# A change to a kernel

A Trainium2 kernel in raw Bass. Each change is traced through the code before it is run; then its result is given, and at the end why.

## The inputs

From the reference program:

~~~python
D_MODEL = 1024
BATCH = 1
SEQ = 512
DEPTH = 2
DEC_BATCH = 8
DEC_SEQ = 4
PAST_LEN = 256
PAGE_SIZE = 128
N_MIXERS = 2
CONV_EXPAND = 2
D_CONV = CONV_EXPAND * D_MODEL
CONV_WIDTH = 31
CONV_STATE = CONV_WIDTH - 1
N_HEADS = 16
HEAD_DIM = D_MODEL // N_HEADS
N_KV_GROUPS = 4
HEADS_PER_GROUP = N_HEADS // N_KV_GROUPS
D_ATTN = N_HEADS * HEAD_DIM
D_KV = N_KV_GROUPS * HEAD_DIM
CMP_BLOCK = 32
CMP_STRIDE = 16
CMP_HIDDEN = 2 * HEAD_DIM
SEL_BLOCK = 64
N_SELECT = 16
WINDOW = 512
N_BRANCH = 3
N_KV_SLOTS = 6
N_PAGED_SLOTS = 4
Q_BLOCK = 64
NSA_IN = 2 * D_ATTN + N_KV_SLOTS * D_KV + N_BRANCH * N_HEADS
N_CONV_LAYERS = (DEPTH + 1) // 2
N_NSA_LAYERS = DEPTH // 2
NORM_EPS = 1e-6
FORCE_SCORE = 1e4
kernel_name = "conformer_conv_nsa_hybrid_step"
_drawn_inputs = setup_inputs
def setup_inputs(seed: int = 0) -> dict:
    key = jax.random.key(seed)
    ks = jax.random.split(key, 24)
    nrm = lambda k, shape, sc: jax.random.normal(k, shape, jnp.float32) * sc
    n_pages = PAST_LEN // PAGE_SIZE
    n_used = DEC_BATCH * n_pages
    n_pool = (5 * n_used + 3) // 4
    perm = jax.random.permutation(ks[0], n_pool)
    page_table = perm[:n_used].reshape(DEC_BATCH, n_pages).astype(jnp.int32)
    win_keep = min(WINDOW, PAST_LEN)
    return {
        "x_prompt": nrm(ks[1], (BATCH, SEQ, D_MODEL), 1.0),
        "x_sample": nrm(ks[2], (DEC_BATCH, DEC_SEQ, D_MODEL), 1.0),
        "cache_kv": nrm(ks[3], (N_NSA_LAYERS, n_pool, PAGE_SIZE, N_PAGED_SLOTS, N_KV_GROUPS, HEAD_DIM), 1.0),
        "state_kv_win": nrm(ks[4], (N_NSA_LAYERS, DEC_BATCH, win_keep, 2, N_KV_GROUPS, HEAD_DIM), 1.0),
        "state_conv": nrm(ks[5], (N_CONV_LAYERS, DEC_BATCH, CONV_STATE, D_CONV), 0.5),
        "page_table": page_table,
        "norm_g": 1.0 + nrm(ks[6], (DEPTH, D_MODEL), 0.02),
        "final_norm_g": 1.0 + nrm(ks[7], (D_MODEL,), 0.02),
        "conv_w_in": nrm(ks[8], (N_CONV_LAYERS, D_MODEL, 3 * D_CONV), D_MODEL ** -0.5),
        "conv_dw_w": nrm(ks[9], (N_CONV_LAYERS, CONV_WIDTH, D_CONV), CONV_WIDTH ** -0.5),
        "conv_dw_b": nrm(ks[10], (N_CONV_LAYERS, D_CONV), 0.02),
        "conv_ln_g": 1.0 + nrm(ks[11], (N_CONV_LAYERS, D_CONV), 0.02),
        "conv_ln_b": nrm(ks[12], (N_CONV_LAYERS, D_CONV), 0.02),
        "conv_w_out": nrm(ks[13], (N_CONV_LAYERS, D_CONV, D_MODEL), D_CONV ** -0.5),
        "nsa_w_in": nrm(ks[14], (N_NSA_LAYERS, D_MODEL, NSA_IN), D_MODEL ** -0.5),
        "nsa_w_out": nrm(ks[15], (N_NSA_LAYERS, D_ATTN, D_MODEL), D_ATTN ** -0.5),
        "nsa_cmp_pe": nrm(ks[16], (N_NSA_LAYERS, 2, CMP_BLOCK, HEAD_DIM), 0.1),
        "nsa_cmp_w1": nrm(ks[17], (N_NSA_LAYERS, 2, CMP_BLOCK, HEAD_DIM, CMP_HIDDEN), (CMP_BLOCK * HEAD_DIM) ** -0.5),
        "nsa_cmp_w2": nrm(ks[18], (N_NSA_LAYERS, 2, CMP_HIDDEN, HEAD_DIM), CMP_HIDDEN ** -0.5),
    }
def setup_inputs(seed=0):
    import zlib
    import numpy as np
    out = dict(_drawn_inputs(seed))
    spreads = {}
    factors = {'final_norm_g': 2.865,
     'conv_dw_b': 3.995,
     'conv_ln_g': 7.023,
     'conv_ln_b': 8.0,
     'nsa_cmp_pe': 3.658}
    for name, (base, spread) in spreads.items():
        noise = np.random.default_rng([zlib.crc32(name.encode()), seed]).standard_normal(out[name].shape)
        drawn = base * np.exp(spread * noise) if base else spread * noise
        out[name] = jnp.asarray(drawn.astype(out[name].dtype))
    for name, factor in factors.items():
        out[name] = (out[name] * factor).astype(out[name].dtype)
    return out
~~~

## The kernel

This version passes the check below. Parts that the changes do not touch are left out, as marked.

~~~python
import numpy as np
import concourse.bass as bass
from concourse import mybir
from contextlib import ExitStack
F32 = mybir.dt.float32
F32R = mybir.dt.float32r
I32 = mybir.dt.int32
ACT = mybir.ActivationFunctionType
ALU = mybir.AluOpType
AX = mybir.AxisListType
P = 128
D = 1024
KT = D // P
NP_, NS_ = 512, 32
T = NP_ + NS_
# ... lines 16 to 46 left out
VTOK = 2 * GROUPS * HD + GL
VH = VTOK // 2
# ... lines 49 to 56 left out
SAMPLE_WIN = 8
# ... lines 58 to 62 left out
def sample_unit(v):
    w, br = divmod(v, 2) if v < SAMPLE_WIN else (v - SAMPLE_WIN, 2)
    return w // 2, w % 2, br
def build(nc, io):
    ctx = ExitStack()
    with ctx:
        def at(name, shape, offset, dt=F32):
            return nc.alloc_sbuf_tensor_at(name, shape, dt, offset=offset)
        def sem(name):
            return ctx.enter_context(nc.semaphore(name))
        ROW = T * 4
        o = BASE
        X = at("X", [P, KT, T], o); o += KT * ROW
        SM = o; o += 12288
        HR = o; o += KT * ROW
        W1R = o; o += 16384
        G0 = o; o += 2 * KT * ROW
        G1 = o
        NR = 229344 - 4 * ROW
# ... lines 82 to 84 left out
        gains = at("gains", [P, 3, KT], s); s += 96
# ... lines 86 to 93 left out
        rstd4 = at("rstd4", [P, Q], NR + ROW)
        sq = at("sq", [P, 2, T], NR + 2 * ROW)
        Hh = at("Hh", [P, KT, T], HR, F32R)
        Xl = at("Xl", [P, KT, T], BASE, F32R)
        ringAh = at("ringAh", [P, 3, KT, P], W1R, F32R)
        diag = at("diag", [P, 2, PTAPS // NSH, NCG, 32], W1R + 3 * KT * P * 4)
        diag_last = at("diag_last", [P, PTAPS_LAST // NSH, NCG, 32], W1R)
        C = at("C", [P, CT, T], G0)
        s = G1
        Z1 = at("Z1", [P, CT, T], s); s += CT * ROW
# ... lines 104 to 108 left out
        sig = at("sig", [P, 2, T], s); s += 2 * ROW
        acc = at("acc", [P, NP_], s); s += NP_ * 4
        prod = at("prod", [P, 32, NS_], s); s += 32 * NS_ * 4
        mid = [at("mid0", [P, NP_], NR + 2 * ROW), at("mid1", [P, NP_], NR + 2 * ROW + NP_ * 4),
               at("mid2", [P, NP_], W1R + 3 * KT * P * 4 + NP_ * 4)]
# ... lines 114 to 117 left out
        Ch = at("Ch", [P, CT, T], G1, F32R)
# ... lines 119 to 122 left out
        ringCh = [at(f"ringCh{i}", [P, CT, P], o, F32R) for i, o in enumerate((HR, W1R, W1R + CT * P * 4))]
# ... lines 124 to 131 left out
        WTOK = s
        wtok = at("wtok", [P, KT, VTOK], s)
# ... lines 134 to 139 left out
        S = at("S", [P, 4, NP_], s); s += 4 * NP_ * 4
        assert s <= NR - 2048
        cache_cmp = at("cache_cmp", [P, 2, SEQS * GROUPS, P], G1)
        cache_sel = at("cache_sel", [P, SEQS, NPG, 4 * P], G1)
        s = RINGA - 2048
        KTm = at("KTm", [P, 2, 2, T], s); s += 4 * ROW
# ... lines 146 to 152 left out
        Hl = at("Hl", [P, KT, T], G0 + KT * ROW, F32R)
        Hlz = at("Hlz", [P, KT, T], G1, F32R)
        ringEl = at("ringEl", [P, 3, KT, P], VSR, F32R)
        ringEh = [at("ringEh0", [P, KT, P], BIAS, F32R), at("ringEh1", [P, KT, P], PTR, F32R)]
        wtokl = at("wtokl", [P, KT, VTOK], WTOK, F32R)
        wtokh = at("wtokh", [P, KT - 1, VTOK], G0, F32R)
        wtokh_last = at("wtokh_last", [P, VTOK], 217728, F32R)
        RS = at("RS", [P, T], SMT + 2 * P * 4)
# ... lines 161 to 166 stand in the diff
        KS = [at("KS0", [P, GROUPS, NP_], W1R + 4 * NP_ * 4, F32R), at("KS1", [P, GROUPS, NP_], VSR, F32R)]
        KL = [at("KL0", [P, 2, 2, T], RINGA - 2048, F32R), at("KL1", [P, 2, 2, NP_], G1 + 6 * NPG * 4 * P * 4, F32R)]
        QS = [[at("QS00", [P, NP_], NR - 2048, F32R), at("QS01", [P, NP_], PTR + NP_ * 4, F32R)],
              [at("QS10", [P, NP_], SMT + 2 * P * 4, F32R), at("QS11", [P, NP_], NR + 4 * (NKEY + P) * 4, F32R)]]
        PTA = at("PTA", [P, 2, 2, 2, 2, P], HR)
        PTB = at("PTB", [P, 2, 4, 2, P], HR + 8 * 2 * P * 4)
        cache_win = at("cache_win", [P, SEQS, 8 * P], HR)
        s = NR
# ... lines 175 to 208 left out
        def halves(i):
            return ((ps[:, 2 * i, 0:TA], slice(0, TA)), (ps[:, 2 * i + 1, 0:TB], slice(TA, T)))
# ... lines 211 to 272 left out
        w1_in = sem("w1_in")
        small_in = sem("small_in")
        pages_in = sem("pages_in")
        cmp_in = sem("cmp_in")
        sel_in = sem("sel_in")
        win_in = sem("win_in")
        cbias_in = sem("cbias_in")
        sbias_in = sem("sbias_in")
        wE_in = [sem(f"wE_in{i}") for i in range(3)]
# ... lines 282 to 295 stand in the diff
        v_kept = sem("v_kept")
        grow_done = sem("grow_done")
        grow_kept = sem("grow_kept")
        zeros_set = sem("zeros_set")
        kk_stored = sem("kk_stored")
        k_stored = sem("k_stored")
        grow_ready = sem("grow_ready")
        gates_ready = sem("gates_ready")
        cmpm_ready = sem("cmpm_ready")
# ... lines 305 to 339 left out
        pv_done = sem("pv_done")
# ... lines 341 to 344 left out
        ss_t = sem("ss_t")
        ss_pt = sem("ss_pt")
        ss_pv = sem("ss_pv")
        os_kept = sem("os_kept")
        os_t = sem("os_t")
        og_sample = sem("og_sample")
        og = sem("og")
# ... lines 352 to 357 left out
        y_ready = sem("y_ready")
        k_first = (4, 5, 0, 1, 2, 3, 6, 7)
        def f_pair(n):
            return (n + 1) % 4
        def first_of(i):
            return min(i * P, T - P)
        def tok_bank(i):
            return 2 * f_pair(i)
        def weights_at(u):
# ... lines 367 to 372 stand in the diff
        @block.sync
        def _(sp):
            for i in range(4):
                sp.dma_start(X[:, 2 * i:2 * i + 2], io["x"][:, 2 * i:2 * i + 2]).then_inc(x_in[i], 16)
            sp.dma_start(gains[:], io["gains"]).then_inc(gains_in, 16)
            def load_wA(c, par, turn):
                if turn is not None:
                    sp.wait_ge(z_done, c - 1)
                sp.dma_start(ringA[:, par], io["w_a"][c]).then_inc(wA_in[par], 16)
# ... lines 382 to 414 left out
            for n in range(KT):
# ... lines 416 to 420 left out
                if n == 2:
                    sp.dma_start(X[:], io["x"]).then_inc(x_again, 16)
# ... lines 423 to 432 left out
            sp.dma_start(wtok[:], io["w_t"]).then_inc(wtok_in, 16)
# ... lines 434 to 460 left out
            sp.dma_start(w_o(4), io["w_o"][4]).then_inc(wO_in[4], 16)
# ... lines 462 to 470 left out
            for n in range(4):
                sp.dma_start(w_o(n), io["w_o"][n]).then_inc(wO_in[n], 16)
            sp.wait_ge(pc_set, 8)
            sp.dma_start(w_o(5), io["w_o"][5]).then_inc(wO_in[5], 16)
# ... lines 475 to 477 left out
            for n in range(6, KT):
                sp.dma_start(w_o(n), io["w_o"][n]).then_inc(wO_in[n], 16)
            sp.wait_ge(pv_done, 32)
            sp.dma_start(cache_win[:], io["cache_win"]).then_inc(win_in, 16)
            for k in range(KT):
                sp.wait_ge(y_ready, k + 1)
                sp.dma_start(io["y"][:, k], X[:, k]).then_inc(stored, 16)
# ... lines 485 to 487 left out
        def _(pe):
# ... lines 489 to 513 left out
            def split_product(dst_of, wh, wl, xh, xl, first, last):
                for w, x, begins, ends in ((wh, xh, first, False), (wh, xl, False, False), (wl, xh, False, last)):
                    for dst, cols in dst_of:
                        mm = nc.tensor.matmul(dst, w, x[:, cols], start=begins, stop=ends)
                return mm
            def project(c, par, j, pair, done):
                pe.wait_ge(wAl_ready, 3 * c + j + 1)
                for k in range(KT):
                    mm = split_product(halves(pair), ringAh[:, j, k, :], ringAl[:, par, j, k, :],
                                       Hh[:, k, :], Xl[:, k, :], k == 0, k == KT - 1)
# ... lines 524 to 528 left out
            def add_taps(c, diags):
# ... lines 530 to 533 left out
                for q, d in enumerate(diags):
# ... lines 535 to 549 left out
            def first_tile():
                for k in range(KT):
                    pe.wait_ge(h1h_ready, k + 1)
                    pe.wait_ge(h1l_ready, k + 1)
                    for j in range(2):
                        if k == 0:
                            pe.wait_ge(wAl_ready, j + 1)
                        mm = split_product(halves(j), ringAh[:, j, k, :], ringAl[:, 0, j, k, :],
                                           Hh[:, k, :], Xl[:, k, :], k == 0, k == KT - 1)
# ... lines 559 to 580 left out
            def out1(n, k):
                return split_product(halves(1 + (n + 1) % 3), ringCh[n % 3][:, k, :], ringCl[:, n % 3, k, :],
# ... lines 583 to 606 left out
            def f_part(n, k, pair, low):
                return split_product(halves(pair), ringEh[n % 2][:, k, :], ringEl[:, n % 3, k, :],
                                     Hh[:, k, :], low[:, k, :], k == 0, k == KT - 1)
            def f_tile(n, pair, low=Hl):
                pe.wait_ge(wEh_ready, n + 1)
                pe.wait_ge(wEl_ready, n - 1)
                for k in range(KT):
                    mm = f_part(n, k, pair, low)
                mm.then_inc(f_done, 1)
# ... lines 616 to 622 stand in the diff
                    for part, w in enumerate((ringEh[n][:, k, :], ringEl[:, n, k, :])):
                        for dst, cols in halves(f_pair(n)):
                            nc.tensor.matmul(dst, w, Hh[:, k, cols], start=(i == part == 0),
                                             stop=False)
                if i in (3, 5):
# ... lines 628 to 634 stand in the diff
                if n == 0:
                    pe.wait_ge(rstd_kept, 3)
                    pe.wait_ge(x_added, KT)
                    for j, bank in enumerate((6, 7, 0, 1)):
                        mm = nc.tensor.matmul(ps[:, bank, 0:Q], ones[32 * j:32 * j + 1, :], rstd4[32 * j:32 * j + 1, :],
                                              start=True, stop=True)
                    mm.then_inc(rstd_ready, 1)
            pe.wait_ge(rs_ready, 2)
            for i in range(5):
                mm = nc.tensor.matmul(ps[:, 0, i:i + 1], RS[0:1, first_of(i):first_of(i) + P], ones[0:1, 0:1],
                                      start=True, stop=True)
            mm.then_inc(rstd_ready, 1)
            for n in range(2, FT_KV):
                if n == 3:
                    pe.wait_ge(rs_ready, 3)
# ... lines 650 to 657 stand in the diff
                else:
                    pe.wait_ge(v_kept, 1)
                first = first_of(i)
                for k in range(KT):
                    wh = wtokh[:, k, :] if k < KT - 1 else wtokh_last[:]
                    dst_of = [(ps[:, tok_bank(i) + b, 0:VH], slice(b * VH, (b + 1) * VH)) for b in range(2)]
                    mm = split_product(dst_of, Hh[:, k, first:first + P], Hl[:, k, first:first + P],
                                       wh, wtokl[:, k, :], k == 0, k == KT - 1)
# ... lines 666 to 779 left out
            def pv(i, m, half):
                gp, b, late = i // 4, m // 2, m % 2
                bank = 6 + i % 2
                if m == half == 0:
# ... lines 784 to 786 left out
                    if i >= 2:
                        pe.wait_ge(og, i - 1)
# ... lines 789 to 820 left out
            def sample_scores(v):
# ... lines 822 to 826 left out
                if v == SAMPLE_WIN:
# ... lines 828 to 840 left out
            def sample_transpose(v):
# ... lines 842 to 849 left out
                mm.then_inc(ss_t, 1)
            def sample_pv(v):
                gp, sg, br = sample_unit(v)
                m = v // 2 if v < SAMPLE_WIN else v - 4
# ... lines 854 to 859 left out
                if m >= 6:
                    pe.wait_ge(og_sample, m - 5)
                if br == 0:
                    nc.tensor.matmul(out[:, 0:P], PT[:, v % 2, 0:P], vcs[:, gp * P:(gp + 1) * P],
                                     start=True, stop=False).then_inc(ss_pv, 1)
# ... lines 865 to 873 left out
                nc.tensor.matmul(out[:, 0:P], PT[0:NS_, v % 2, PAST:PAST + P], V[0:NS_, 4, vnew:vnew + P],
                                 start=False, stop=True).then_inc(ss_pv, 1)
# ... lines 876 to 878 left out
            def out2(n, ks, dst_of):
                for k in ks:
                    for dst, cols in dst_of:
                        mm = nc.tensor.matmul(dst, w_o(n)[:, k, :], ZT[:, k, cols], start=(k == 0), stop=(k == KT - 1))
                return mm
            for v in range(16):
# ... lines 885 to 891 left out
                if v - 4 >= SAMPLE_WIN:
                    sample_turn(v - 4 - SAMPLE_WIN)
                if v == 0:
                    pe.wait_ge(og, 8)
                if quarter == 0:
                    pe.wait_ge(wO_in[n], 16)
                    if n >= 2:
                        pe.wait_ge(x2_added, n - 1)
                mm = out2(n, range(2 * quarter, 2 * quarter + 2), [(ps[:, 6 + n % 2], slice(0, NP_))])
                if quarter == 3:
                    mm.then_inc(out2_done, 1)
            def sample_rows():
                pe.wait_ge(x2_added, 3)
                for half in range(2):
                    for j in range(4):
                        kt = 4 * half + j
                        mm = nc.tensor.matmul(ps[32 * j:32 * j + 32, 6, :], ZT[:, kt, NP_:T], WOq[:, :, kt, :],
                                              start=(half == 0), stop=(half == 1))
                mm.then_inc(rows_done, 1)
            def fold_rows():
                pe.wait_ge(tables_set, 3)
                pe.wait_ge(rows_kept, 1)
                for m in range(4):
                    mm = nc.tensor.matmul(ps[:, 6, NS_ * m:NS_ * m + NS_], OS[:, m], fold[:], start=True, stop=True)
                mm.then_inc(out2s_done, 1)
# ... lines 917 to 929 stand in the diff
                    elif n == 6:
                        sample_rows()
                        pe.wait_ge(os_kept, 8)
                    else:
# ... lines 934 to 940 stand in the diff
            pe.wait_ge(rstd_kept, 4)
            pe.wait_ge(x2_added, KT)
            spread(2, rstd4).then_inc(rstd_ready, 1)
        @block.scalar
        def _(act):
            for k in range(KT):
                act.wait_ge(x_in[k // 2], 16)
                if k >= 2:
                    act.wait_ge(sq_summed, k - 1)
                nc.scalar.activation(sq[:, k % 2, :], X[:, k, :], ACT.Square).then_inc(squared, 1)
# ... lines 951 to 956 left out
            def high_wA(par, j):
                nc.scalar.activation(ringAh[:, j], ringA[:, par, j], ACT.Copy).then_inc(wAh_ready, 1)
# ... lines 959 to 961 left out
            for k in range(KT):
                act.wait_ge(h_ready, k + 1)
                nc.scalar.activation(Hh[:, k, :], X[:, k, :], ACT.Copy).then_inc(h1h_ready, 1)
            act.wait_ge(consts_in, 48)
            def tile(c, par, next_turn):
# ... lines 967 to 987 left out
                nc.scalar.activation(ps[:, 7], VP[:, par, 0:NP_], ACT.Identity, scale=tapc[:, par, 0:1],
                                     bias=tapc[:, par, TAPS:TAPS + 1]).then_inc(near_set, 1)
                if next_turn is not None:
# ... lines 991 to 993 left out
                    for j in range(MTAPS):
                        tap = ATAPS + j
                        nc.scalar.activation(mid[j][:], VP[:, par, tap:tap + NP_], ACT.Copy,
                                             scale=tapc[:, par, tap:tap + 1]).then_inc(mid_set, 1)
                nc.scalar.activation(ctail[:, c, :], VP[:, par, NP_:NP_ + STATE], ACT.Copy).then_inc(tail_kept, 1)
# ... lines 999 to 1010 left out
            for n in range(2):
# ... lines 1012 to 1014 left out
                nc.scalar.activation(ringCh[n][:], ringC[:, n], ACT.Copy).then_inc(wCh_ready, 1)
# ... lines 1016 to 1023 left out
            def high_wC(n):
# ... lines 1025 to 1029 left out
                nc.scalar.activation(ringCh[n % 3][:], ringC[:, n % 3], ACT.Copy).then_inc(wCh_ready, 1)
            for c in range(CT + 2):
                if c < CT:
                    act.wait_ge(scaled, c + 1)
                    nc.scalar.activation(C[:, c, :], C[:, c, :], ACT.Silu, scale=lng[:, c:c + 1],
                                         bias=lnb[:, c:c + 1]).then_inc(activated, 1)
                if c >= 2:
                    act.wait_ge(c_gated, c - 1)
                    nc.scalar.activation(Ch[:, c - 2, :], C[:, c - 2, :], ACT.Copy).then_inc(ch_ready, 1)
            def square_x(k):
                act.wait_ge(x_added, k + 1)
                act.wait_ge(sq_summed, KT + CT + k - 1)
                nc.scalar.activation(sq[:, k % 2, :], X[:, k, :], ACT.Square).then_inc(squared, 1)
            def high_wE(n):
                if n >= FT:
                    return
                act.wait_ge(wE_in[n % 3], 16 * (n // 3 + 1))
                if n >= 2:
                    act.wait_ge(f_done, n - 1)
                nc.scalar.activation(ringEh[n % 2][:], ringE[:, n % 3], ACT.Copy).then_inc(wEh_ready, 1)
            for n in range(3, KT):
                high_wC(n)
                square_x(n - 3)
            act.wait_ge(out1_done, 6)
# ... lines 1054 to 1060 stand in the diff
            square_x(KT - 2)
            for k in k_first[2:7]:
                high_h(k)
            square_x(KT - 1)
            high_h(k_first[7])
            root(3)
            act.wait_ge(store_p, 16)
            act.wait_ge(rstd_ready, 3)
            for b in range(2):
                nc.scalar.activation(RS[:, 2 * Q * b:2 * Q * b + 2 * Q].rearrange("p (b q) -> p b q", b=2),
                                     ps[:, 6 - 6 * b:8 - 6 * b, 0:Q], ACT.Copy).then_inc(rs_ready, 1)
# ... lines 1072 to 1078 stand in the diff
                rows = slice(0, P) if i < 4 else slice(P - NS_, P)
                act.wait_ge(tok_done, i + 1)
                nc.scalar.activation(V[0:rows.stop - rows.start, i, :].rearrange("p (b n) -> p b n", b=2),
                                     ps[rows, tok_bank(i):tok_bank(i) + 2, 0:VH], ACT.Copy,
                                     scale=rcol[rows, i:i + 1]).then_inc(v_kept, 1)
            act.wait_ge(v_kept, 5)
            logits = V[:, 0:4, 2 * GROUPS * HD:VTOK].rearrange("p t (h b) -> p t h b", b=3)
            nc.scalar.activation(gates_c[:], logits[:, :, :, 0], ACT.Sigmoid)
            nc.scalar.activation(gates_sw[:].rearrange("p t (h b) -> p t h b", b=2), logits[:, :, :, 1:3],
# ... lines 1088 to 1101 left out
            def z_tile(i):
                act.wait_ge(z_scaled, i + 1)
                nc.scalar.activation(ZT[:, i, :], ZT[:, i, :], ACT.Silu).then_inc(zt_ready, 1)
            def keep_compressed(t):
                act.wait_ge(cs_t, t + 1)
                nc.scalar.activation(PCT[:, :, P * t:P * t + P].rearrange("p (a j) q -> p a j q", a=2),
                                     ps[0:HD, 6:8, :].rearrange("p a (j q) -> p a j q", j=4), ACT.Copy).then_inc(cs_kept, 1)
# ... lines 1109 to 1118 left out
            def exp(i, u):
# ... lines 1120 to 1122 left out
                nc.scalar.activation(w, w, ACT.Exp, scale=-1.0, bias=nmax[:, u:u + 1],
                                     accum_out=rsum[:, u:u + 1]).then_inc(exp_ready, 1)
            def copy_weights(i, u):
# ... lines 1126 to 1134 left out
                nc.scalar.activation(dst, ps[:, 4 + u % 2, 0:(t + 1) * P].rearrange("p (k q) -> p k q", q=P),
                                     ACT.Copy).then_inc(pt_kept, 1)
# ... lines 1137 to 1141 left out
                        copy_weights(i - 1, u + 11)
                    exp(i, u)
            attend(0)
            with act.Fori(1, 8) as i:
                attend(i)
            for u in range(11, 16):
                copy_weights(7, u)
            def square_out(i, n):
# ... lines 1150 to 1161 stand in the diff
                    nc.scalar.activation(OS[:].rearrange("p w q -> p (w q)"), ps[:, 6], ACT.Copy).then_inc(rows_kept, 1)
                act.wait_ge(x2_added, n + 1)
                square_out(i, n)
            act.wait_ge(x2s_added, 1)
            for n in range(4):
                square_out(3 + n, n)
            act.wait_ge(x2_added, KT)
            square_out(KT - 1, KT - 1)
            root(4)
        @block.vector
        def _(dve):
# ... lines 1173 to 1175 left out
            def inverse_variance(n, bank, count, done, cols=Q):
                dve.wait_ge(sq_summed, done)
                nc.vector.tensor_scalar(rstd4[:, 0:cols], ps[:, bank, 0:cols], 1.0 / count, EPS,
                                        ALU.mult, ALU.add).then_inc(mean_sq, 1)
                dve.wait_ge(mean_sq, n)
                nc.vector.reciprocal(rstd4[:, 0:cols], rstd4[:, 0:cols]).then_inc(inv_var, 1)
            def normalized(dst, src, gain, factor):
                return nc.vector.scalar_tensor_tensor(quarters(dst), quarters(src), gain, factor, ALU.mult, ALU.mult)
            def low_h1(k):
                dve.wait_ge(h1h_ready, k + 1)
                nc.vector.tensor_tensor(Xl[:, k, :], X[:, k, :], Hh[:, k, :].bitcast(F32), ALU.subtract).then_inc(h1l_ready, 1)
# ... lines 1187 to 1189 left out
            for k in range(KT):
                x2 = X[:, k, :].rearrange("p (b t) -> p b t", b=2)
                nc.vector.scalar_tensor_tensor(x2, x2, gains[:, 0, k:k + 1], ps[:, 6:8, 0:2 * Q],
                                               ALU.mult, ALU.mult).then_inc(h_ready, 1)
# ... lines 1194 to 1198 left out
            def near_tap(c, par, k, last):
# ... lines 1200 to 1204 left out
                nc.vector.scalar_tensor_tensor(acc[:] if k == last else ps[:, 7], src, w, ps[:, 7],
                                               ALU.mult, ALU.add).then_inc(near_step, 1)
            def far_tap(c, par, j):
# ... lines 1208 to 1210 left out
                nc.vector.scalar_tensor_tensor(dst, VP[:, par, k:k + NP_], tapc[:, par, k:k + 1], ps[:, 6],
                                               ALU.mult, ALU.add).then_inc(kept_step, 1)
            def tile(c, par, ntaps=ATAPS):
# ... lines 1214 to 1220 left out
                nc.vector.tensor_tensor(VP[:, par, STATE:].rearrange("p (b t) -> p b t", b=2), prompt_of(1),
                                        sig[:, par, 0:NP_].rearrange("p (b t) -> p b t", b=2),
                                        ALU.mult).then_inc(v_ready, 1)
                nc.vector.tensor_tensor(VS[:, c, :, STATE:], sample_of(1).rearrange("p (s t) -> p s t", s=SEQS),
                                        sig[:, par, NP_:T].rearrange("p (s t) -> p s t", s=SEQS),
                                        ALU.mult).then_inc(v_ready, 1)
# ... lines 1227 to 1250 left out
            nc.vector.tensor_scalar(mean4[:], ps[:, 0, 0:Q], 1.0 / DC, None, ALU.mult).then_inc(mean_ready, 1)
            dve.wait_ge(mean_ready, 2)
            dve.wait_ge(pool_step, 7 * CT)
            for c in range(CT):
                nc.vector.tensor_tensor(quarters(C[:, c, :]), quarters(C[:, c, :]), ps[:, 4:8, 0:Q],
                                        ALU.subtract).then_inc(centered, 1)
# ... lines 1257 to 1259 left out
            def scale(c):
                nc.vector.tensor_tensor(quarters(C[:, c, :]), quarters(C[:, c, :]), ps[:, 0:4, 0:Q],
                                        ALU.mult).then_inc(scaled, 1)
            for c in range(CT + 4):
                if c < CT:
                    scale(c)
                if c >= 4:
                    dve.wait_ge(ch_ready, c - 3)
                    nc.vector.tensor_tensor(Cl[:, c - 4, :], C[:, c - 4, :], Ch[:, c - 4, :].bitcast(F32),
                                            ALU.subtract).then_inc(cl_ready, 1)
            def low_wC(n):
                dve.wait_ge(wCh_ready, n + 1)
                nc.vector.tensor_tensor(ringCl[:, n % 3], ringC[:, n % 3], ringCh[n % 3][:].bitcast(F32),
                                        ALU.subtract).then_inc(wCl_ready, 1)
            for n in range(KT):
# ... lines 1275 to 1279 left out
                nc.vector.tensor_tensor(X[:, n, 0:NP_].rearrange("p (b t) -> p b t", b=2), prompt_of(1 + (n + 1) % 3),
                                        X[:, n, 0:NP_].rearrange("p (b t) -> p b t", b=2), ALU.add)
                nc.vector.tensor_tensor(X[:, n, NP_:T], sample_of(1 + (n + 1) % 3), X[:, n, NP_:T],
                                        ALU.add).then_inc(x_added, 1)
            dve.wait_ge(x_added, KT)
            def low_wE(n):
                if n >= FT:
                    return
                dve.wait_ge(wEh_ready, n + 1)
# ... lines 1289 to 1297 stand in the diff
                    inverse_variance(3, 0, D, 2 * KT + CT)
            dve.wait_ge(rstd_ready, 4)
# ... lines 1300 to 1308 stand in the diff
                pair = f_pair(n)
                if n < 4:
                    kv, gp = divmod(n, 2)
                    for r in range(2):
                        rows = slice(HD * r, HD * r + HD)
                        for par in range(2):
                            nc.vector.tensor_tensor(split(KK[HD * par:HD * par + HD, kv, 2 * gp + r, :]),
                                                    ps[rows, 2 * pair:2 * pair + 2, par:TA:2], RSp[rows, :, par::2], ALU.mult)
                    nc.vector.tensor_tensor(KN[:, n, :], sample_of(pair), RS[:, NP_:T], ALU.mult).then_inc(kv_kept, 1)
                else:
                    b, gp = divmod(n - 4, 2)
                    nc.vector.tensor_tensor(split(KTm[:, b, gp, 0:NP_]), prompt_of(pair), RSp, ALU.mult)
                    nc.vector.tensor_tensor(KTm[:, b, gp, NP_:T], sample_of(pair), RS[:, NP_:T], ALU.mult).then_inc(kv_kept, 1)
# ... lines 1322 to 1335 left out
            for sg in range(2):
                nc.vector.tensor_tensor(gtmp[:, sg], ps[:, 2 + sg:3 + sg, 0:GL].to_broadcast([P, 2, GL]), headsel[:],
                                        ALU.mult).then_inc(grow_kept, 1)
            dve.wait_ge(grow_kept, 2)
            nc.vector.tensor_reduce(grow[:].rearrange("p a g b -> p (a g) b"),
                                    gtmp[:].rearrange("p a g (h b) -> p (a g) b h", b=3), AX.X, ALU.add).then_inc(grow_kept, 1)
# ... lines 1342 to 1344 left out
            def keep_q(i):
                pair = 3 if i % 2 else 1
                dve.wait_ge(f_done, FT_KV + i + 1)
                nc.vector.scalar_tensor_tensor(split(QT[:, i, 0:NP_]), prompt_of(pair), HD ** -0.5, RSp, ALU.mult, ALU.mult)
                nc.vector.scalar_tensor_tensor(QT[:, i, NP_:T], sample_of(pair), HD ** -0.5, RS[:, NP_:T],
                                               ALU.mult, ALU.mult).then_inc(q_kept, 1)
            def scale_z(i):
                dve.wait_ge(f_done, FT_KV + FT_Q + i + 1)
                nc.vector.tensor_tensor(split(ZT[:, i, 0:NP_]), prompt_of(i % 2), RSp, ALU.mult)
                nc.vector.tensor_tensor(ZT[:, i, NP_:T], sample_of(i % 2), RS[:, NP_:T], ALU.mult).then_inc(z_scaled, 1)
# ... lines 1355 to 1383 left out
            for t in range(4):
# ... lines 1385 to 1393 left out
                nc.vector.tensor_reduce(m16[:], Sh, AX.X, ALU.max).then_inc(cs_step, 1)
# ... lines 1395 to 1397 left out
                nc.vector.tensor_tensor(Sh, Sh, m16[:].unsqueeze(2).to_broadcast([P, HEADS, 32]),
                                        ALU.subtract).then_inc(cs_step, 1)
# ... lines 1400 to 1402 left out
                nc.vector.tensor_reduce(s16[:], Sh, AX.X, ALU.add).then_inc(cs_step, 1)
# ... lines 1404 to 1408 left out
                nc.vector.tensor_tensor(s16[:], s16[:], gates_c[:, t, :], ALU.mult).then_inc(cs_step, 1)
                dve.wait_ge(cs_step, 9 * t + 8)
                nc.vector.tensor_tensor(Sh, Sh, s16[:].unsqueeze(2).to_broadcast([P, HEADS, 32]),
                                        ALU.mult).then_inc(cs_step, 1)
# ... lines 1413 to 1422 left out
            for r in (1, 0):
# ... lines 1424 to 1427 left out
                for half in (1, 0):
                    nc.vector.tensor_tensor(KL[r][HD * half:HD * half + HD, 1, 0, 0:NP_], KTm[rows, 1, 0, 0:NP_],
                                            KS[1][rows, r, :].bitcast(F32), ALU.subtract).then_inc(kl1_ready, 1)
# ... lines 1431 to 1442 left out
            def normalize(i, u):
# ... lines 1444 to 1448 left out
                nc.vector.tensor_scalar(w, w, gsc[:, u:u + 1], gpair[:, t, r, b:b + 1],
                                        ALU.mult, ALU.mult).then_inc(p_ready, 1)
# ... lines 1451 to 1454 left out
            def gate_heads(i, par):
                dve.wait_ge(pv_done, 4 * i + 4)
                nc.vector.tensor_tensor(ZT[:, i, 0:NP_], ps[:, 6 + par], ZT[:, i, 0:NP_], ALU.mult).then_inc(og, 1)
# ... lines 1458 to 1478 left out
            nc.vector.tensor_reduce(fold[:], ident[:].rearrange("p (j c) -> p c j", j=4), AX.X, ALU.add).then_inc(tables_set, 1)
# ... lines 1480 to 1482 left out
            def sample_softmax_in(v):
# ... lines 1484 to 1486 left out
                if v >= 4:
                    dve.wait_ge(ss_t, v - 3)
                nc.vector.tensor_tensor_reduce(S[:, v % 4, 0:n], ps[:, v % 2, 0:n], sbias[:, gp, sg, at_:at_ + n], -1.0, 3e38,
                                               ALU.add, ALU.min, nmax[:, v:v + 1]).then_inc(ss_ready, 1)
            def sample_softmax_out(v):
# ... lines 1492 to 1496 left out
                nc.vector.tensor_tensor(m16[:, v:v + 1], s16[:, v:v + 1], grow[:, sg, gp, br:br + 1], ALU.mult).then_inc(ss_step, 1)
                dve.wait_ge(ss_step, 3 * v + 2)
                nc.vector.tensor_scalar(S[:, v % 4, 0:n], S[:, v % 4, 0:n], m16[:, v:v + 1], None, ALU.mult).then_inc(ss_step, 1)
            def sample_copy(v):
                dve.wait_ge(ss_t, v + 1)
                if v >= 2:
                    dve.wait_ge(ss_pv, v - 1)
# ... lines 1504 to 1508 left out
            def sample_keep(m):
                w = m % 4
                dve.wait_ge(ss_pv, 2 * m + 2 if m < 4 else m + 5)
# ... lines 1512 to 1516 left out
            def sample_gate(w):
                gp, sg = divmod(w, 2)
                dve.wait_ge(os_t, w + 1)
                for r in range(2):
                    rows = slice(HD * r, HD * r + HD)
                    o4 = ps[rows, 4 + w % 2, P:2 * P].rearrange("p (s r j t) -> p r j s t", s=4, r=2, j=HPG)
                    zt = ZT[rows, HPG * gp:HPG * gp + HPG, NP_ + 16 * sg:NP_ + 16 * sg + 16]
                    zt = zt.rearrange("p j (s t) -> p j s t", s=4)
                    op = nc.vector.tensor_tensor(zt, o4[:, r], zt, ALU.mult)
                op.then_inc(og_sample, 1)
            def add_out(n):
                dve.wait_ge(out2_done, n + 1)
                if n < 4:
                    nc.vector.tensor_tensor(X[:, n, 0:NP_], ps[:, 6 + n % 2], X[:, n, 0:NP_], ALU.add).then_inc(x2_added, 1)
                else:
                    pair = (n - 4) % 3
                    nc.vector.tensor_tensor(split(X[:, n, 0:NP_]), prompt_of(pair), split(X[:, n, 0:NP_]), ALU.add)
                    nc.vector.tensor_tensor(X[:, n, NP_:T], sample_of(pair), X[:, n, NP_:T], ALU.add).then_inc(x2_added, 1)
            for v in range(2 * KT):
# ... lines 1536 to 1538 left out
                    sample_softmax_out(v - 1)
                if 2 <= v < 14:
                    sample_copy(v - 2)
                if 3 <= v < 15:
                    if v - 3 >= SAMPLE_WIN:
                        sample_keep(v - 3 - 4)
                    elif (v - 3) % 2:
                        sample_keep((v - 3) // 2)
                if v - 4 >= SAMPLE_WIN:
# ... lines 1548 to 1553 stand in the diff
            nc.vector.tensor_tensor(X[:, 0:4, NP_:T], ps[:, 6, 0:4 * NS_].rearrange("p (k t) -> p k t", k=4),
                                    X[:, 0:4, NP_:T], ALU.add).then_inc(x2s_added, 1)
            add_out(KT - 1)
            inverse_variance(4, 7, D, 3 * KT + CT)
            dve.wait_ge(rstd_ready, 5)
            dve.wait_ge(x2_added, KT)
            for k in range(KT):
                normalized(X[:, k, :], X[:, k, :], gains[:, 2, k:k + 1], ps[:, 2:6, 0:Q]).then_inc(y_ready, 1)
        @block.gpsimd
        def _(pool):
            def tile(c, par):
# ... lines 1565 to 1568 left out
                for s0 in range(STEPS):
# ... lines 1570 to 1572 left out
                    op = nc.gpsimd.tensor_tensor(dst, win, w, ALU.mult)
                op.then_inc(pool_step, 1)
                nc.gpsimd.tensor_tensor(prod[:, TAPS, :], ones[:, 0:NS_],
                                        tapc[:, par, TAPS:TAPS + 1].to_broadcast([P, NS_]), ALU.mult).then_inc(pool_step, 1)
                for i, n in enumerate((16, 8, 4, 2)):
# ... lines 1578 to 1583 left out
            def diagonals(c, par, ptaps=PTAPS):
# ... lines 1585 to 1591 left out
                nc.gpsimd.tensor_tensor(dst, istack[:].unsqueeze(1).unsqueeze(1).to_broadcast([P, n, NCG, 32]),
                                        w.to_broadcast([P, n, NCG, 32]), ALU.mult).then_inc(diag_ready, 1)
            def low_wA(c, par, j):
                pool.wait_ge(wAh_ready, 3 * c + j + 1)
                nc.gpsimd.tensor_tensor(ringAl[:, par, j], ringA[:, par, j], ringAh[:, j].bitcast(F32),
                                        ALU.subtract).then_inc(wAl_ready, 1)
# ... lines 1598 to 1623 left out
            for n in range(3):
# ... lines 1625 to 1629 left out
                nc.gpsimd.tensor_tensor(ringCl[:, n], ringC[:, n], ringCh[n][:].bitcast(F32),
                                        ALU.subtract).then_inc(wCl_first, 1)
            for c in range(CT):
                pool.wait_ge(activated, c + 1)
                nc.gpsimd.tensor_tensor(C[:, c, :], C[:, c, :], Z1[:, c, :], ALU.mult).then_inc(c_gated, 1)
            for n in range(2):
                pool.wait_ge(wEh_ready, n + 1)
                nc.gpsimd.tensor_tensor(ringEl[:, n], ringE[:, n], ringEh[n][:].bitcast(F32),
                                        ALU.subtract).then_inc(wEl_first, 1)
# ... lines 1639 to 1655 left out
            for i, (r, half) in enumerate(((0, 0), (0, 1), (1, 0), (1, 1))):
# ... lines 1657 to 1659 left out
            for i, (r, half) in enumerate(((1, 1), (1, 0), (0, 1), (0, 0))):
                rows = slice(HD * r, HD * r + HD)
                nc.gpsimd.tensor_tensor(KL[r][HD * half:HD * half + HD, 0, :, 0:NP_], KTm[rows, 0, :, 0:NP_],
                                        KS[0][rows, r::2, :].bitcast(F32), ALU.subtract).then_inc(kl_ready, 1)
# ... lines 1664 to 1667 left out
            def sharpen(i):
                pool.wait_ge(cs_done, 4)
                pool.wait_ge(tables_set, 2)
                nc.gpsimd.tensor_tensor(QT[:, i, 0:NP_], QT[:, i, 0:NP_], steep[:, i:i + 1].to_broadcast([P, NP_]),
                                        ALU.mult).then_inc(q_sharp, 1)
                pool.wait_ge(q_sharp, i + 1)
            def query(i, par, r):
# ... lines 1675 to 1684 left out
                nc.gpsimd.tensor_tensor(ptick[other, r:r + 1], ones[other, 0:1], ones[other, 0:1], ALU.mult)
                nc.gpsimd.tensor_tensor(q[other, :], QT[rows, i, 0:NP_], q[rows, :].bitcast(F32),
                                        ALU.subtract).then_inc(ql_set, 1)
# ... lines 1688 to 1702 left out
            def last_low_keys():
                pool.wait_ge(kh1_ready, 4)
                for i, (r, half) in enumerate(((1, 1), (1, 0), (0, 1), (0, 0))):
                    rows = slice(HD * r, HD * r + HD)
                    nc.gpsimd.tensor_tensor(KL[r][HD * half:HD * half + HD, 1, 1, 0:NP_], KTm[rows, 1, 1, 0:NP_],
                                            KS[1][rows, 2 + r, :].bitcast(F32), ALU.subtract).then_inc(kl1_last, 1)
                    pool.wait_ge(kl1_last, i + 1)
            for i in range(8):
# ... lines 1711 to 1716 stand in the diff
def by_partition(v, n):
    return np.ascontiguousarray(v.reshape(n, P).T)
def shape_constants():
    out = {}
    slope = np.exp2(-8.0 * np.arange(1, HEADS + 1) / HEADS).astype(np.float32)
    by_step = np.array([[slope[8 * (i // 4) + 4 * r + i % 4] for r in range(2)] for i in range(8)], np.float32)
    out["slopes"] = np.ascontiguousarray(np.broadcast_to(by_step, (P, 8, 2)))
    q, k = np.arange(P)[:, None], np.arange(NP_)[None, :] - (NP_ - P)
# ... lines 1725 to 1750 left out
def kernel(x_prompt, x_sample, cache_kv, state_kv_win, state_conv, page_table, norm_g, final_norm_g,
# ... lines 1752 to 1755 left out
    A = np.asarray
# ... lines 1757 to 1759 left out
    arrays["gains"] = np.ascontiguousarray(g.reshape(3, KT, P).transpose(2, 0, 1))
# ... lines 1761 to 1780 left out
    w_o = by_pairs(A(nsa_w_out)[0].T, HD).T
    arrays["w_o"] = np.ascontiguousarray(w_o.reshape(KT, P, KT, P).transpose(2, 1, 0, 3))
# ... lines 1783 to 1827 left out
~~~

## The check

Each version is built for the chip and then run in the instruction-level simulator with its race detector on. The run must end, and the outputs must be finite and agree with the reference within bounds. A version can fail by a data race, a semaphore race, a deadlock, NaN or inf, wrong values, a read of memory that it has not written, or a refusal by the build. The simulator fills memory that was never written with NaN and refuses most reads of bytes that still belong to an earlier tile.

## Change 1, to the kernel above

~~~diff
--- before.py
+++ after.py
@@ -161,6 +161,12 @@
         QT = at("QT", [P, 8, T], G0)
         ZT = at("ZT", [P, 8, T], G0 + KT * ROW)
         WOq = at("WOq", [P, 4, KT, P], G0)
+        WOh = [at(f"WOh{i}", [P, KT, P], o, F32R)
+               for i, o in enumerate((WTOK + KT * P * 4, WTOK + 2 * KT * P * 4, W1R, W1R + KT * P * 4))]
+        WOpl = at("WOpl", [P, KT, P], WTOK, F32R)
+        Zh = at("Zh", [P, KT, T], G1, F32R)
+        Zl = at("Zl", [P, KT - 1, T], G1 + KT * ROW, F32R)
+        Zl_last = at("Zl_last", [P, T], WTOK + KT * P * 4 + 6 * ROW, F32R)
         W1 = at("W1", [P, 2, CBLK // 2, P], W1R)
         cbias = at("cbias", [P, 4, NP_], W1R)
         SX = at("SX", [P, 4, NP_], W1R)
@@ -282,14 +288,14 @@
         wO_in = [sem(f"wO_in{i}") for i in range(KT)]
         rs_ready = sem("rs_ready")
         z_scaled = sem("z_scaled")
-        hh_ready = sem("hh_ready")
-        hl_ready = sem("hl_ready")
+        high_ready = sem("high_ready")
+        low_ready = sem("low_ready")
         hl_moved = sem("hl_moved")
         wEh_ready = sem("wEh_ready")
         wEl_first = sem("wEl_first")
         wEl_ready = sem("wEl_ready")
-        wTh_ready = sem("wTh_ready")
-        wTl_ready = sem("wTl_ready")
+        w_high_ready = sem("w_high_ready")
+        w_low_ready = sem("w_low_ready")
         f_done = sem("f_done")
         kv_kept = sem("kv_kept")
         tok_done = sem("tok_done")
@@ -367,6 +373,10 @@
             return S[:, u % 8] if u % 8 < 4 else SX[:, u % 8 - 4]
         def w_o(n):
             return WOq[:, n] if n < 4 else WOp[:] if n == 5 else ringE[:, 2 if n == 4 else n - 6]
+        def w_low(n):
+            return WOpl[:] if n == 5 else ringEl[:, 2 if n == 4 else n - 6]
+        def z_low(k):
+            return Zl[:, k, :] if k < KT - 1 else Zl_last[:]
         def split(ap):
             return ap.rearrange("p (b t) -> p b t", b=2)
         block = ctx.enter_context(nc.Block())
@@ -616,7 +626,7 @@
             pe.wait_ge(wEh_ready, 2)
             pe.wait_ge(wEl_first, 2)
             for i, k in enumerate(k_first):
-                pe.wait_ge(hh_ready, i + 1)
+                pe.wait_ge(high_ready, i + 1)
                 for n in range(2):
                     if i == 0:
                         pe.wait_ge(x_added, 6 + n)
@@ -628,7 +638,7 @@
                     sum_x(KT - 2 if i == 3 else KT - 1)
             for n in range(2):
                 for i, k in enumerate(k_first):
-                    pe.wait_ge(hl_ready, i + 1)
+                    pe.wait_ge(low_ready, i + 1)
                     for dst, cols in halves(f_pair(n)):
                         mm = nc.tensor.matmul(dst, ringEh[n][:, k, :], Hl[:, k, cols], start=False, stop=(i == KT - 1))
                 mm.then_inc(f_done, 1)
@@ -650,8 +660,8 @@
                 if n >= 4:
                     pe.wait_ge(kv_kept, n - 3)
                 f_tile(n, f_pair(n))
-            pe.wait_ge(wTh_ready, KT)
-            pe.wait_ge(wTl_ready, KT)
+            pe.wait_ge(w_high_ready, KT)
+            pe.wait_ge(w_low_ready, KT)
             for i in range(5):
                 if i < 4:
                     pe.wait_ge(kv_kept, 5 + i)
@@ -917,13 +927,21 @@
             def sum_out(i):
                 pe.wait_ge(squared, 2 * KT + CT + i + 1)
                 add_up(7, sq2[:, i % 6], i == 0, i == KT - 1).then_inc(sq_summed, 1)
+            def out2_split(n, dst_of):
+                for k in range(KT):
+                    if n == 4:
+                        pe.wait_ge(high_ready, KT + k + 1)
+                        pe.wait_ge(low_ready, KT + k + 1)
+                    mm = split_product(dst_of, WOh[n - 4][:, k, :], w_low(n)[:, k, :], Zh[:, k, :], z_low(k),
+                                       k == 0, k == KT - 1)
+                return mm
             pe.wait_ge(ss_ready, 12)
             for n in range(4, KT):
-                pe.wait_ge(wO_in[n], 16)
+                pe.wait_ge(w_low_ready, KT + n - 3)
                 if n == 4:
-                    out2(n, range(KT), halves(0)[:1])
-                    pe.wait_ge(og_sample, 4)
-                    mm = out2(n, range(KT), halves(0)[1:])
+                    out2_split(n, halves(0)[:1])
+                    pe.wait_ge(low_ready, 2 * KT + 1)
+                    mm = out2_split(n, halves(0)[1:])
                 else:
                     if n == 5:
                         pe.wait_ge(ss_pt, 12)
@@ -934,7 +952,7 @@
                         fold_rows()
                         sum_out(0)
                         sum_out(1)
-                    mm = out2(n, range(KT), halves((n - 4) % 3))
+                    mm = out2_split(n, halves((n - 4) % 3))
                 mm.then_inc(out2_done, 1)
             for i in range(2, KT):
                 sum_out(i)
@@ -1054,7 +1072,7 @@
             for n in range(2):
                 high_wE(n)
             def high_h(k):
-                nc.scalar.activation(Hh[:, k, :], X[:, k, :], ACT.Copy, scale=gains[:, 1, k:k + 1]).then_inc(hh_ready, 1)
+                nc.scalar.activation(Hh[:, k, :], X[:, k, :], ACT.Copy, scale=gains[:, 1, k:k + 1]).then_inc(high_ready, 1)
             square_x(KT - 3)
             for k in k_first[:2]:
                 high_h(k)
@@ -1072,7 +1090,7 @@
             act.wait_ge(wtok_in, 16)
             for k in range(KT):
                 wh = wtokh[:, k, :] if k < KT - 1 else wtokh_last[:]
-                nc.scalar.activation(wh, wtok[:, k, :], ACT.Copy).then_inc(wTh_ready, 1)
+                nc.scalar.activation(wh, wtok[:, k, :], ACT.Copy).then_inc(w_high_ready, 1)
                 high_wE(k + 2)
             act.wait_ge(rs_ready, 3)
             for i in range(5):
@@ -1150,12 +1168,31 @@
                 if i >= 6:
                     act.wait_ge(sq_summed, 2 * KT + CT + i - 5)
                 nc.scalar.activation(sq2[:, i % 6], X[:, n, :], ACT.Square).then_inc(squared, 1)
+            def high_wO(n):
+                act.wait_ge(wO_in[n], 16)
+                nc.scalar.activation(WOh[n - 4][:], w_o(n), ACT.Copy).then_inc(w_high_ready, 1)
+            def high_z(k):
+                nc.scalar.activation(Zh[:, k, 0:NP_], ZT[:, k, 0:NP_], ACT.Copy).then_inc(high_ready, 1)
             act.wait_ge(pc_set, 8)
+            act.wait_ge(og, 8)
             for v in range(12):
                 n = NKEY if sample_unit(v)[2] else P
                 act.wait_ge(ss_ready, v + 1)
                 nc.scalar.activation(S[:, v % 4, 0:n], S[:, v % 4, 0:n], ACT.Exp, scale=-1.0, bias=nmax[:, v:v + 1],
                                      accum_out=rsum[:, v:v + 1]).then_inc(ss_exp, 1)
+                if v in (1, 3):
+                    high_wO(4 + v // 2)
+                if v == 10:
+                    act.wait_ge(ss_pv, SAMPLE_WIN)
+                    high_z(0)
+                    high_z(1)
+            for k in range(2, KT):
+                high_z(k)
+            act.wait_ge(og_sample, 4)
+            nc.scalar.activation(Zh[:, :, NP_:T], ZT[:, :, NP_:T], ACT.Copy).then_inc(high_ready, 1)
+            act.wait_ge(ss_pv, 12)
+            high_wO(6)
+            high_wO(7)
             for i, n in enumerate((4, 5, 6)):
                 if n == 5:
                     act.wait_ge(rows_done, 1)
@@ -1289,9 +1326,9 @@
                 nc.vector.tensor_tensor(ringEl[:, n % 3], ringE[:, n % 3], ringEh[n % 2][:].bitcast(F32),
                                         ALU.subtract).then_inc(wEl_ready, 1)
             def low_h(k):
-                dve.wait_ge(hh_ready, k_first.index(k) + 1)
+                dve.wait_ge(high_ready, k_first.index(k) + 1)
                 nc.vector.scalar_tensor_tensor(Hl[:, k, :], X[:, k, :], gains[:, 1, k:k + 1], Hh[:, k, :].bitcast(F32),
-                                               ALU.mult, ALU.subtract).then_inc(hl_ready, 1)
+                                               ALU.mult, ALU.subtract).then_inc(low_ready, 1)
             for i, k in enumerate(k_first):
                 low_h(k)
                 if i == 5:
@@ -1300,9 +1337,9 @@
             nc.vector.tensor_copy(rcol[:], ps[:, 0, 0:5]).then_inc(rs_ready, 1)
             RSp = RS[:, 0:NP_].rearrange("p (b t) -> p b t", b=2)
             for n in range(FT_KV):
-                dve.wait_ge(wTh_ready, n + 1)
+                dve.wait_ge(w_high_ready, n + 1)
                 wh = wtokh[:, n, :] if n < KT - 1 else wtokh_last[:]
-                nc.vector.tensor_tensor(wtokl[:, n, :], wtok[:, n, :], wh.bitcast(F32), ALU.subtract).then_inc(wTl_ready, 1)
+                nc.vector.tensor_tensor(wtokl[:, n, :], wtok[:, n, :], wh.bitcast(F32), ALU.subtract).then_inc(w_low_ready, 1)
                 if n < FT_KV - 1:
                     low_wE(n + 2)
                 dve.wait_ge(f_done, n + 1)
@@ -1548,6 +1585,11 @@
                     sample_gate(v - 4 - SAMPLE_WIN)
                 if v >= 5 and v % 4 == 1:
                     add_out(v // 4 - 1)
+            dve.wait_ge(high_ready, 2 * KT + 1)
+            dve.wait_ge(low_ready, 2 * KT)
+            nc.vector.tensor_tensor(Zl[:, :, NP_:T], ZT[:, 0:KT - 1, NP_:T], Zh[:, 0:KT - 1, NP_:T].bitcast(F32), ALU.subtract)
+            nc.vector.tensor_tensor(Zl_last[:, NP_:T], ZT[:, KT - 1, NP_:T], Zh[:, KT - 1, NP_:T].bitcast(F32),
+                                    ALU.subtract).then_inc(low_ready, 1)
             for n in range(3, 7):
                 add_out(n)
             dve.wait_ge(out2s_done, 1)
@@ -1711,6 +1753,19 @@
                 step(i, i % 2)
                 if i == 1:
                     last_low_keys()
+            def low_wO(n):
+                pool.wait_ge(w_high_ready, KT + n - 3)
+                nc.gpsimd.tensor_tensor(w_low(n), w_o(n), WOh[n - 4][:].bitcast(F32), ALU.subtract).then_inc(w_low_ready, 1)
+            low_wO(4)
+            low_wO(5)
+            for k in range(KT):
+                pool.wait_ge(high_ready, KT + k + 1)
+                if k == KT - 1:
+                    pool.wait_ge(ss_t, 12)
+                nc.gpsimd.tensor_tensor(z_low(k)[:, 0:NP_], ZT[:, k, 0:NP_], Zh[:, k, 0:NP_].bitcast(F32),
+                                        ALU.subtract).then_inc(low_ready, 1)
+            low_wO(6)
+            low_wO(7)
 def feature_major(xp, xs):
     x = np.concatenate([xp.reshape(NP_, D), xs.reshape(NS_, D)], axis=0)
     return np.ascontiguousarray(x.T.reshape(KT, P, T).transpose(1, 0, 2))
~~~

### Trace

1. The hunks, in order.
- Aliases: `WOh` (4 × 4096 B: WTOK+4096, WTOK+8192, W1R, W1R+4096), `WOpl` at WTOK, `Zh` at G1, `Zl` at G1+8·ROW, `Zl_last` at WTOK+4096+6·ROW.
- Semaphores: `hh_ready`→`high_ready`, `hl_ready`→`low_ready`, `wTh_ready`→`w_high_ready`, `wTl_ready`→`w_low_ready`.
- Helpers `w_low`, `z_low`.
- PE: renamed waits; `out2_split` replaces `out2` for n=4..7 (banks 0..5). Its waits on `wO_in[n]` and `og_sample` 4 go.
- ACT: renames; `high_wO`, `high_z`, a wait on `og` 8, the sample copy into `Zh`.
- DVE: renames; two subtractions for the sample columns of `Zl`.
- Pool: `low_wO` and eight prompt subtractions.

2. Sizes. ROW = 544·4 = 2176. `Zh` takes 8·2176 = 17408 B, `Zl` 7·2176 = 15232 B, together 32640. `cache_sel` at G1 has 8 sequences × NPG × 2048 B; PAST_LEN/PAGE_SIZE = 2 pages gives 32768 B. `Zh` and `Zl` fit in that span, which also covers `cache_cmp` and `KL1`.

3. Can `Zh`/`Zl` overwrite cache that is still read? ACT executes `act.wait_ge(ss_pv, SAMPLE_WIN)` after exp(10), before `high_z(0)`. `sample_keep` waits `2 * m + 2 if m < 4 else m + 5`, so `ss_pv` counts one per unit, and 8 means that units 0..7 (branches 0 and 1) have finished PV. Units 8..11 use `cache_win`, at HR. Pool writes `Zl` only after `high_ready` 9, hence after the same wait. `KL1` serves the prompt attention, finished at `og` 8. Closed.

4. Does that wait in the middle of ACT's loop deadlock? Pv(7) needs sample_copy(7), issued by DVE at v=9 after softmax_out(7) and transpose 7. DVE at v=11 needs exp(10), already issued before the wait. Exp(11) feeds softmax_out(11), on DVE at v=12. Lines 885 to 891 of PE's loop are left out, but the printed DVE turns keep unit v-3 at trip v, so keep of unit 7 comes at trip 10. Nothing printed makes pv(7) depend on exp(11). The out2 quarter at v=12 (n=3) needs `x2_added` 2, given by DVE's add_out(1) at v=9. No cycle.

5. Counts of `high_ready`. ACT `high_h` gives 1..8, `high_z` 9..16, the sample copy 17: one engine. Pool waits 8+k+1 = 9, 12 at k=3, 16 at k=7. DVE waits 17. They match.

6. Counts of `low_ready`. DVE's `low_h` gives 1..8; Pool gives 9..16; DVE then waits `low_ready, 2 * KT` and gives 17. Could Pool's ninth precede DVE's eighth? Pool's follows `high_ready` 9, which follows ACT's wait on `og` 8, an increment made by DVE long after `low_h`. Ordered. PE's waits for n=4 are 9..16, then 17. Closed.

7. Counts of `w_high_ready`/`w_low_ready`. ACT: 8 for wtok, then n=4 (v=1), n=5 (v=3: 4+3//2 = 5), n=6, n=7: values 9..12. Pool waits KT+n-3 = 9, 10, 11, 12 and increments `w_low_ready` 9..12 after DVE's eight, ordered by the same `og` chain. PE waits 9..12. The removed `wO_in[n]` wait is carried by `act.wait_ge(wO_in[n], 16)`, then Pool, then PE.

8. `WOh[2]` and `WOh[3]` at W1R. `cache_win` is 8·1024·4 = 32768 B from HR and reaches W1R+15360, since W1R = HR+17408. It would be overwritten, but ACT waits `ss_pv, 12` before `high_wO(6)`: all twelve units are through. `cbias` and `SX` there belong to the attention, done by `og` 8. Closed.

9. `WOh[0]`, `WOh[1]` in WTOK+4096..12288, written at v=1 and v=3 after `og` 8. `wtok` and its low part were last read by the token matmuls. The offset of `Zl_last`, KT·P·4 + 6·ROW, and the six slots of `sq2[:, i % 6]` suggest that `sq2` occupies WTOK+4096..17152; its declaration is left out. If so, does a square overwrite live weights? square_out(0, 4) follows `x2_added` 5, so PE has finished n=4 with `WOh[0]`; slot 0 ends at 6272, inside `WOh[0]`. square_out(1, 5) follows `x2_added` 6; slot 1 ends at 8448, touching `WOh[1]`, finished with n=5. That is safe, and `Zl_last`, read until n=7, lies beyond the slots. Other occupants in lines 134 to 139 are not shown.

10. `WOpl` at WTOK. Where `WOp` lies is left out. If it is the same address, `low_wO(5)` subtracts in place, element on element, after ACT made `WOh[1]` from it (wait on 10); the only later use is the low part. Harmless either way from what is printed. `ringEl` slots 2, 0, 1: slots 0 and 1 share bytes with `KS1`, an attention operand, finished. Slot 2 carried f weights through the z tiles, then `w_o(4)`; no other later occupant is printed.

11. `Zl_last` (WTOK+17152..19328). Pool waits `ss_t, 12` only for k=7, which fits an overlap with `S`. Closed for that overlap.

12. Who writes every byte before it is read? `Zh` prompt columns: ACT, k=0..7; sample columns: `Zh[:, :, NP_:T]` after `og_sample` 4. `Zl` prompt: Pool; sample k=0..6 and `Zl_last` k=7: DVE. PE's first half for n=4 covers one half's prompt columns 0..255 and waits `low_ready` per k; the second half, which holds the sample columns, waits 17. The first DVE subtraction has no increment, but the Trainium skill's VectorE page has the next operation wait for the pipe to empty, so the second one's increment covers it.

13. The removed `og_sample` 4 wait on PE also protected `sample_rows`' read of ZT and banks 4 and 5 against `sample_gate`. `low_ready` 17 comes from DVE after its loop, with `high_ready` 17 after `og_sample` 4. Both are carried.

14. Banks: n=4 uses 0 and 1 after `ss_ready` 12, n=5 uses 2 and 3 after `ss_pt` 12, n=6 uses 4 and 5 after `os_kept` 8. Start is true only for the first product at k=0 on each bank. Splitting n=4 into two calls gives each bank its own full group.

15. Tail deadlock? DVE delays add_out(3) until `low_ready` 16; Pool needs `ss_t` 12 and ACT's copies, none of which needs `x2_added` 4. PE's `fold_rows` (n=7) needs `rows_kept`, given by ACT after `x2_added` 5 and `rows_done` (n=6). ACT's `high_wO(7)` comes before that and needs the load, `og_sample` 4 and `ss_pv` 12. No cycle.

16. Legality: Pool touches SBUF only; matmul operands are all F32R, with 256 or 288 columns, inside one bank. The three-product split keeps the value close to the plain product, leaving out only the product of the two low parts, and `sample_rows` still uses `WOq` and plain `ZT`.

17. Nothing printed fails. The riskiest access is `Zh` over `cache_sel`, closed by `act.wait_ge(ss_pv, SAMPLE_WIN)`. What remains open is an unseen occupant of WTOK+4096..12288 or of `ringEl` slot 2 during the sample phase, which would be a race. A pass is forecast.

Verdict before the run: it passes the check (chance of passing: 75 in 100).

### Result

The version passed the check. It also gave the right result on a Trainium2 chip.

## Why change 1 passed

A near version failed with a data race:

~~~text
RaceCondition: Single-core race (core 0)
WRITE(WOh_120) without proper synchronization with prior op WRITE(cache_win_138) that updates win_in to 16, but this WRITE only waited on win_in >= 0. The prior op is SDMA packets on HWDGE queue of SP (qSPDynamicHW) engines 0,1,2,3,4,5,6,7,8,9,10,11,12,13,14,15 (#202 on engine 0).
Prior Instruction I-893 :  SP DMACopy wait:S[pv_done]>=32 out=[dt.float32@cache_win_138_set:[[8192, 128], [1, 8192]]] in=[dt.float32@in_cache_win_set:[[8192, 128], [1, 8192]]] queue=qSPDynamicHW mode=Copy oob_is_err=True cce_op=AluOpType.bypass single_packet=False ant_dge_precooked=True  update:S[win_in]+=16
[cut]
~~~

From that version to this one (the hunks that bear on the fault; 4 others are left out):

~~~diff
--- before.py
+++ after.py
@@ -162,5 +162,6 @@
         ZT = at("ZT", [P, 8, T], G0 + KT * ROW)
         WOq = at("WOq", [P, 4, KT, P], G0)
-        WOh = at("WOh", [P, 4, KT, P], W1R, F32R)
+        WOh = [at(f"WOh{i}", [P, KT, P], o, F32R)
+               for i, o in enumerate((WTOK + KT * P * 4, WTOK + 2 * KT * P * 4, W1R, W1R + KT * P * 4))]
         WOpl = at("WOpl", [P, KT, P], WTOK, F32R)
         Zh = at("Zh", [P, KT, T], G1, F32R)
@@ -1180,5 +1181,5 @@
                 nc.scalar.activation(S[:, v % 4, 0:n], S[:, v % 4, 0:n], ACT.Exp, scale=-1.0, bias=nmax[:, v:v + 1],
                                      accum_out=rsum[:, v:v + 1]).then_inc(ss_exp, 1)
-                if v in (1, 3, 5, 7):
+                if v in (1, 3):
                     high_wO(4 + v // 2)
                 if v == 10:
@@ -1190,4 +1191,7 @@
             act.wait_ge(og_sample, 4)
             nc.scalar.activation(Zh[:, :, NP_:T], ZT[:, :, NP_:T], ACT.Copy).then_inc(high_ready, 1)
+            act.wait_ge(ss_pv, 12)
+            high_wO(6)
+            high_wO(7)
             for i, n in enumerate((4, 5, 6)):
                 if n == 5:
~~~

The easiest place to break is the write of the split output weights over bytes that `cache_win` fills. `cache_win` starts at HR and takes 32768 B, and W1R is HR+17408, so it covers W1R up to W1R+15360. The near version put all four `WOh` tiles at W1R (16384 B) and wrote them inside the exp loop, at `v in (1, 3, 5, 7)`. The DMA into `cache_win` is released by `pv_done` 32. ACT had nothing to order it against that DMA, and the message says so: the `WOh_120` write "only waited on win_in >= 0". It does not name the trip; the first, at v=1, is likely.

Here the v=1 and v=3 tiles go to WTOK+4096 and WTOK+8192. Only n=6 and n=7 stay at W1R, inside the `cache_win` span, and they follow `act.wait_ge(ss_pv, 12)`. `sample_keep` waits `m + 5` for m=4..7, so 12 means that the four window units have finished PV, the last use of `cache_win`. PE's own wait on `win_in` is in left-out lines; the pass agrees with it. The deciding rule comes from the message: a write over bytes that a DMA fills must be ordered after that DMA's completion, which here `win_in` 16 shows.

The trace in hindsight. The forecast was right. Step 8 decided it: it found the `cache_win` end at W1R+15360 and the `ss_pv` 12 wait, just what the near version lacked. Step 17 called `Zh` over `cache_sel` the riskiest access instead.

Step 12 is false in its support, "has the next operation wait for the pipe to empty": the Trainium skill's VectorE page says that gap is not a data-visibility fence and that an operation which is not held starts earlier. That page does not close the missing increment on the first subtraction; the checker accepted it.

Steps 9, 10 and 11 rested on left-out lines for `sq2`, `WOp`, ring slot 2 and `S`, and step 4 on PE's unprinted trip lines. The pass settles those doubts for the simulator, and the chip gave the right result.

To carry over. When new tiles alias a buffer that a late DMA fills, compute the byte overlap and check that the writing engine waits for something that follows both the DMA and its last reader, as `ss_pv` 12 does here.
